# A change to a kernel

A Trainium2 kernel in Tile. Each change is traced through the code before it is run; then its result is given, and at the end why.

## The inputs

From the reference program:

~~~python
D_MODEL = 1024
BATCH = 1
SEQ = 256
DEPTH = 1
DEC_BATCH = 1
DEC_SEQ = 2048
PAST_LEN = 128
GRID_W = 64
WIN_ROWS = 8
WIN_COLS = 16
NA_HEADS = 8
NA_HEAD_DIM = D_MODEL // 16
NA_WIDTH = NA_HEADS * NA_HEAD_DIM
F_GROUPS = 8
F_GROUP_DIM = D_MODEL // 16
F_WIDTH = F_GROUPS * F_GROUP_DIM
MIX_WIDTH = NA_WIDTH + F_WIDTH
IN_WIDTH = 4 * NA_WIDTH + 2 * F_WIDTH
Q_BLOCK_COLS = 16
N_COL_BLOCKS = GRID_W // Q_BLOCK_COLS
K_SLAB_COLS = 2 * Q_BLOCK_COLS
RMS_EPS = 1e-6
NEG_INF = -1e30
kernel_name = 'hybrid_na_fourier_encoder'
_drawn_inputs = setup_inputs
def setup_inputs(seed: int = 0) -> dict:
    key = jax.random.key(seed)
    ks = jax.random.split(key, 12)
    f32 = jnp.float32
    nrm = lambda k, shp: jax.random.normal(k, shp, f32)
    return {
        'x_prompt': nrm(ks[0], (BATCH, SEQ, D_MODEL)),
        'x_sample': nrm(ks[1], (DEC_BATCH, DEC_SEQ, D_MODEL)),
        'w_in': nrm(ks[2], (DEPTH, D_MODEL, IN_WIDTH)) * D_MODEL ** -0.5,
        'rpb': nrm(ks[3], (DEPTH, NA_HEADS, 2 * WIN_ROWS - 1, 2 * WIN_COLS - 1)) * 0.5,
        'w_fourier': nrm(ks[4], (DEPTH, F_WIDTH, F_WIDTH)) * F_WIDTH ** -0.5,
        'b_fourier': nrm(ks[5], (DEPTH, F_WIDTH)) * 0.01,
        'g_pre': 1.0 + 0.1 * nrm(ks[6], (DEPTH, D_MODEL)),
        'g_na': 1.0 + 0.1 * nrm(ks[7], (DEPTH, NA_WIDTH)),
        'g_f': 1.0 + 0.1 * nrm(ks[8], (DEPTH, F_WIDTH)),
        'w_out': nrm(ks[9], (DEPTH, MIX_WIDTH, D_MODEL)) * MIX_WIDTH ** -0.5,
        'g_post': 1.0 + 0.1 * nrm(ks[10], (DEPTH, D_MODEL)),
    }
def setup_inputs(seed=0):
    import zlib
    import numpy as np
    out = dict(_drawn_inputs(seed))
    spreads = {}
    factors = {'b_fourier': 7.811}
    for name, (base, spread) in spreads.items():
        noise = np.random.default_rng([zlib.crc32(name.encode()), seed]).standard_normal(out[name].shape)
        drawn = base * np.exp(spread * noise) if base else spread * noise
        out[name] = __import__('jax').numpy.asarray(drawn.astype(out[name].dtype))
    for name, factor in factors.items():
        out[name] = (out[name] * factor).astype(out[name].dtype)
    return out
~~~

## The kernel

This version passes the check below.

~~~python
from collections import deque
from contextlib import ExitStack
import numpy as np
import concourse.bacc as bacc
import concourse.bass as bass
import concourse.tile as tile
from concourse import mybir
from concourse.bass_utils import run_bass_kernel_spmd
F32 = mybir.dt.float32
F32R = mybir.dt.float32r
I32 = mybir.dt.int32
AF = mybir.ActivationFunctionType
ALU = mybir.AluOpType
PSUM = bass.MemoryType.PSUM
DRAM = bass.MemoryType.DRAM
TP, TS = 256, 2048
T = TP + TS
D = 1024
KC = 8
NA = 512
EPS = 1e-6
BIG = 1e30
NCOL = 1154
NG = 9
ORDER = [0, 1, 8, 2, 3, 4, 5, 6, 7]
LAG = 3
FS = 9
FN = 5
YB = 3
FR = 4
AS = 12
AR = 14
WS0 = 1
WB = 2
EB = 4
MEND = 108
MAN = {mybir.EngineType.Activation, mybir.EngineType.DVE, mybir.EngineType.Pool, mybir.EngineType.SP}
def constants():
    c = {}
    c["ident"] = np.eye(128, dtype=np.float32)
    n1 = np.arange(128)
    f1 = np.zeros((128, 128))
    for k1 in range(64):
        f1[:, 2 * k1] = np.cos(2 * np.pi * ((k1 * n1) % 128) / 128)
        f1[:, 2 * k1 + 1] = np.sin(2 * np.pi * ((k1 * n1) % 128) / 128) if k1 else (-1.0) ** n1
    c["f1"] = f1
    nrm = 1.0 / np.sqrt(2048 * 64)
    n2 = np.arange(16)
    d = np.zeros((128, 16, 128))
    for g in range(16):
        for kl in range(4):
            k1 = 4 * g + kl
            for k2 in range(16):
                if k1:
                    k = k1 + 128 * k2
                elif k2 < 8:
                    k = 128 * k2
                else:
                    k = 64 + 128 * (k2 - 8)
                co = np.cos(2 * np.pi * ((n2 * k) % 2048) / 2048) * nrm
                si = np.sin(2 * np.pi * ((n2 * k) % 2048) / 2048) * nrm
                ca = k2 * 4 + kl
                cb = 64 + ca
                r0 = (kl * 2) * 16 + n2
                r1 = (kl * 2 + 1) * 16 + n2
                if k1:
                    d[r0, g, ca] = co
                    d[r1, g, ca] = -si
                    d[r0, g, cb] = si
                    d[r1, g, cb] = co
                else:
                    r = r0 if k2 < 8 else r1
                    d[r, g, ca] = co
                    d[r, g, cb] = si
    c["d2"] = d
    dn = np.zeros((128, 2))
    dn[:16, 0] = ((-1.0) ** n2) * nrm
    c["dnyq"] = dn
    n = np.arange(256)[:, None]
    k = np.arange(129)[None, :]
    ang = 2 * np.pi * ((n * k) % 256) / 256
    f256 = np.concatenate([np.cos(ang), np.sin(ang)], axis=1) / np.sqrt(256 * 64)
    c["f256"] = f256.reshape(2, 128, 258).transpose(1, 0, 2)
    j = np.arange(64)
    a64 = 2 * np.pi * ((j[:, None] * j[None, :]) % 64) / 64
    cs = np.zeros((128, 2, 128))
    for b in range(2):
        s = slice(64 * b, 64 * b + 64)
        cs[s, 0, s] = np.cos(a64)
        cs[s, 1, s] = np.sin(a64)
    c["cs"] = cs
    cm = np.zeros((128, 2, 40))
    for p in range(128):
        cc = 31 - p % 32
        for b in range(2):
            qc = 32 * b + cc
            ws = min(max(qc - 8, 0), 48)
            kc = 24 * b + np.arange(40)
            cm[p, b] = np.where((kc >= ws) & (kc < ws + 16), 0.0, BIG)
    c["cmask"] = cm.reshape(128, 80)
    rm = np.zeros((128, 11))
    for p in range(128):
        rr = p // 32
        i = np.arange(11)
        rm[p] = np.where((i - rr >= 0) & (i - rr < 8), 0.0, BIG)
    c["rmask"] = rm
    return {k: np.ascontiguousarray(v.astype(np.float32)) for k, v in c.items()}
def layout(inp):
    a = {}
    x = np.concatenate([inp["x_prompt"].reshape(TP, D), inp["x_sample"].reshape(TS, D)], 0)
    a["xn"] = x
    a["xt"] = x.reshape(18, 128, KC, 128).transpose(0, 3, 2, 1)
    w = inp["w_in"][0].reshape(KC, 128, 6, 512)
    q, k, v, za, u, zf = [w[:, :, i] for i in range(6)]
    a["wvu"] = np.stack([m[:, :, h * 256:(h + 1) * 256].reshape(2, 4, 128, 256).transpose(0, 2, 1, 3)
                         for m in (v, u) for h in range(2)])
    a["wz"] = np.stack([m[:, :, h * 128:(h + 1) * 128].transpose(1, 0, 2) for m in (zf, za, k, q) for h in range(4)])
    rpb = inp["rpb"][0]
    rp = np.zeros((4, 8, 12, 79), rpb.dtype)
    for rr in range(4):
        rp[rr, :, :, 24:55] = rpb[:, 3 - rr:15 - rr, :]
    a["rp"] = rp.reshape(4, 96, 79)
    a["wf"] = inp["w_fourier"][0].reshape(4, 128, 512).transpose(1, 0, 2)
    a["bf"] = inp["b_fourier"][0].reshape(4, 128).T
    a["gpre"] = inp["g_pre"][0].reshape(KC, 128).T
    a["gmix"] = np.concatenate([inp["g_na"][0], inp["g_f"][0]]).reshape(8, 128).T
    a["wo"] = inp["w_out"][0].reshape(2, 4, 128, D)
    a["gpost"] = inp["g_post"][0].reshape(1, D)
    return {k: np.ascontiguousarray(v) for k, v in a.items()}
def pbc(ap, n=128):
    return bass.AP(tensor=ap.tensor, offset=ap.offset, ap=[[0, n]] + [list(d) for d in ap.ap[1:]])
def newton(nc, y, s, t):
    if y.shape[-1] == 1:
        nc.vector.scalar_tensor_tensor(out=t, in0=y, scalar=s, in1=y, op0=ALU.mult, op1=ALU.mult)
    else:
        nc.vector.tensor_tensor(out=t, in0=y, in1=y, op=ALU.mult)
        nc.vector.tensor_tensor(out=t, in0=t, in1=s, op=ALU.mult)
    nc.vector.tensor_scalar(t, t, -0.5, 1.5, ALU.mult, ALU.add)
def rsqrt_act(nc, pool, dst, ssum, n, scale):
    s = pool.tile([128, n], F32, tag="rs", name="rs")
    nc.vector.tensor_scalar(s, ssum, scale, EPS, ALU.mult, ALU.add)
    y = pool.tile([128, n], F32, tag="ry", name="ry")
    nc.scalar.activation(y, s, AF.Sqrt)
    nc.vector.reciprocal(y, y)
    t = pool.tile([128, n], F32, tag="rt", name="rt")
    newton(nc, y, s, t)
    nc.vector.tensor_tensor(out=dst, in0=y, in1=t, op=ALU.mult)
def rsqrt_dve(nc, pool, dst, ssum, n, scale):
    s = pool.tile([128, n], F32, tag="ds", name="ds")
    nc.vector.tensor_scalar(s, ssum, scale, EPS, ALU.mult, ALU.add)
    i = pool.tile([128, n], I32, tag="di", name="di")
    nc.vector.tensor_scalar(i, s.bitcast(I32), 1, None, ALU.logical_shift_right)
    nc.vector.tensor_scalar(i, i, -1, 0x5F3759DF, ALU.mult, ALU.add)
    y = i.bitcast(F32)
    t = pool.tile([128, n], F32, tag="dt", name="dt")
    for k in range(3):
        newton(nc, y, s, t)
        o = dst if k == 2 else pool.tile([128, n], F32, tag="dy%d" % k, name="dy")
        nc.vector.tensor_tensor(out=o, in0=y, in1=t, op=ALU.mult)
        y = o
def mm3(nc, out, lh, ll, rh, rl, first, last):
    nc.tensor.matmul(out, lh, rh, start=first, stop=False)
    nc.tensor.matmul(out, lh, rl, start=False, stop=False)
    nc.tensor.matmul(out, ll, rh, start=False, stop=last)
def build(tc, A, O):
    nc = tc.nc
    es = ExitStack()
    es.enter_context(tc.manual_schedule(engines={mybir.EngineType.PE}))
    cst = es.enter_context(tc.tile_pool(name="cst", bufs=1))
    dr = es.enter_context(tc.tile_pool(name="dr", bufs=1, space=DRAM))
    qD = dr.tile([4, 2, 64, 2, T], F32, name="qD")
    kD = dr.tile([4, 2, 64, 2, T], F32, name="kD")
    vD = dr.tile([2, 36, 32, 512], F32, name="vD")
    zD = dr.tile([2, 512, T], F32, name="zD")
    ZD = dr.tile([128, 16, 512], F32, name="ZD")
    uD = dr.tile([TP, 512], F32, name="uD")
    invD = dr.tile([1, T], F32, name="invD")
    sD = dr.tile([1, T], F32, name="sD")
    oD = dr.tile([T, D], F32, name="oD")
    yD = dr.tile([2, 4, 128, T], F32, name="yD")
    woD = dr.tile([2, 2, 4, 128, D], F32, name="woD")
    ident = cst.tile([128, 128], F32, name="ident")
    ones = cst.tile([128, 1], F32, name="ones")
    nc.vector.memset(ones, 1.0)
    gpre = cst.tile([128, KC], F32, name="gpre")
    gpq = cst.tile([128, KC], F32, name="gpq")
    gmix = cst.tile([128, KC], F32, name="gmix")
    bfs = cst.tile([128, 4], F32, name="bfs")
    invt = cst.tile([128, 18], F32, name="invt")
    invu = cst.tile([128, 16], F32, name="invu")
    invf = cst.tile([128, 18], F32, name="invf")
    inva = cst.tile([128, 18], F32, name="inva")
    dnyq = cst.tile([128, 2], F32, name="dnyq")
    cm = cst.tile([128, 2, 40], F32, name="cm")
    rmask = cst.tile([128, 11], F32, name="rmask")
    pf = ExitStack()
    gp = pf.enter_context(tc.tile_pool(name="gp", bufs=NG))
    ph = ExitStack()
    st = ph.enter_context(tc.tile_pool(name="st", bufs=2))
    hp = ph.enter_context(tc.tile_pool(name="hp", bufs=1))
    ps = ph.enter_context(tc.tile_pool(name="psA", bufs=5, space=PSUM))
    hH = hp.tile([128, KC, T], F32R, name="hH")
    hL = hp.tile([128, KC, T], F32R, name="hL")
    inv_bc = hp.tile([128, T], F32, name="inv_bc")
    def gt(shape, dtype, name):
        return gp.tile(shape, dtype, tag="g", name=name)
    def load(shape, src, name):
        t = gt(shape, F32, name)
        nc.sync.dma_start(t, src)
        return t
    def split(raw, shape, g, eng):
        eng.tensor_tensor(out=raw, in0=raw, in1=g.unsqueeze(2).to_broadcast(shape), op=ALU.mult)
        wh = gt(shape, F32R, "wh")
        nc.scalar.copy(wh, raw)
        wl = gt(shape, F32R, "wl")
        nc.vector.tensor_tensor(out=wl, in0=raw, in1=wh.bitcast(F32), op=ALU.subtract)
        return wh, wl
    WS = [128, 4, 256]
    def load_vu(i):
        return [load(WS, A["wvu"][i, j], "wr") for j in range(2)]
    def split_vu(raws, eng):
        return [split(raws[j], WS, gpre[:, 4 * j:4 * j + 4], eng) for j in range(2)]
    def xload(c):
        return load([128, KC, 128], A["xt"][c], "xr")
    raws = [load(WS, A["wvu"][0, 0], "wr")]
    nc.sync.dma_start(gpre, A["gpre"])
    xs = [xload(0)]
    raws.append(load(WS, A["wvu"][0, 1], "wr"))
    xs.append(xload(1))
    w = []
    for j in range(2):
        wh = gt(WS, F32R, "wh")
        wl = gt(WS, F32R, "wl")
        w.append((wh, wl))
    def split0(j):
        wh, wl = w[j]
        for k in range(4):
            g = gpre[:, 4 * j + k:4 * j + k + 1]
            nc.scalar.activation(wh[:, k], raws[j][:, k], AF.Copy, scale=g)
            nc.vector.scalar_tensor_tensor(out=wl[:, k], in0=raws[j][:, k], scalar=g, in1=wh[:, k].bitcast(F32),
                                           op0=ALU.mult, op1=ALU.subtract)
    split0(0)
    def proj_tok(out, cols, w):
        for k in range(KC):
            wh, wl = w[k // 4]
            mm3(nc, out, hH[:, k, cols], hL[:, k, cols], wh[:, k % 4, :], wl[:, k % 4, :], k == 0, k == KC - 1)
    def v_mm(t, w):
        p = ps.tile([128, 256], F32, tag="mm", name="pv")
        proj_tok(p, slice(t * 128, t * 128 + 128), w)
        return p
    def v_out(t, half, p):
        o = st.tile([128, 512], F32, tag="f", name="vo", bufs=3)
        nc.scalar.activation(o[:, :256], p, AF.Copy, scale=invt[:, t:t + 1])
        for r in range(2):
            nc.sync.dma_start(vD[:, 2 * t + r, :, half * 256:half * 256 + 256], o[64 * r:64 * r + 64, :256])
    f1 = st.tile([128, 128], F32, name="f1", bufs=1)
    f1h = st.tile([128, 128], F32R, name="f1h", bufs=1)
    f1l = st.tile([128, 128], F32R, name="f1l", bufs=1)
    for c in range(18):
        cs = slice(c * 128, c * 128 + 128)
        xr = xs[c]
        nc.scalar.copy(hH[:, :, cs], xr)
        (nc.gpsimd if c % 2 else nc.vector).tensor_tensor(out=hL[:, :, cs], in0=xr, in1=hH[:, :, cs].bitcast(F32),
                                                          op=ALU.subtract)
        if c == 0:
            split0(1)
        if True:
            nc.scalar.activation(xr, xr, AF.Square)
        else:
            nc.gpsimd.tensor_tensor(out=xr, in0=xr, in1=xr, op=ALU.mult)
        sq = st.tile([128, 128], F32, tag="sq", name="sq")
        nc.vector.tensor_reduce(out=sq, in_=xr.rearrange("p k t -> p t k"), axis=mybir.AxisListType.X, op=ALU.add)
        if c < 16:
            xs.append(xload(c + 2))
        if c == 16:
            raws = load_vu(1)
        vp = v_mm(c, w)
        if c % 2 == 0:
            psq, vp0 = sq, vp
        else:
            pst = ps.tile([128, 2], F32, tag="st", name="pst", bufs=1)
            nc.tensor.matmul(pst[:, 0:1], psq, ones, start=True, stop=True)
            nc.tensor.matmul(pst[:, 1:2], sq, ones, start=True, stop=True)
            rsqrt_act(nc, st, invt[:, c - 1:c + 1], pst, 2, 1.0 / D)
            v_out(c - 1, 0, vp0)
            v_out(c, 0, vp)
        if c == 7:
            for t, n in ((ident, "ident"), (gmix, "gmix"), (bfs, "bf"), (dnyq, "dnyq"), (rmask, "rmask"), (f1, "f1")):
                nc.sync.dma_start(t, A[n])
            nc.sync.dma_start(cm, A["cmask"].rearrange("p (b x) -> p b x", b=2))
            nc.vector.tensor_scalar(gpq, gpre, -0.125, None, ALU.mult)
            nc.scalar.copy(f1h, f1)
            nc.vector.tensor_tensor(out=f1l, in0=f1, in1=f1h.bitcast(F32), op=ALU.subtract)
    nc.sync.dma_start(invD.rearrange("o (t p) -> p (o t)", p=128), invt)
    nc.sync.dma_start(invu, invD[0:1, TP:].rearrange("o (p n) -> p (o n)", n=16))
    nc.sync.dma_start(inv_bc, pbc(invD[0:1, :]))
    w = split_vu(raws, nc.gpsimd)
    raws = load_vu(2)
    for t in range(18):
        v_out(t, 1, v_mm(t, w))
    pend = []
    def u_stage1(n2, half, uh, ul):
        pz = ps.tile([128, 256], F32, tag="pz", name="pz", bufs=2)
        mm3(nc, pz, f1h, f1l, uh[:, :256], ul[:, :256], True, True)
        z = st.tile([128, 512], F32, tag="f", name="z", bufs=3)
        nc.vector.tensor_copy(z[:, :256], pz)
        nc.sync.dma_start(ZD[:, n2, half * 256:half * 256 + 256], z[:, :256])
    BS = [128, KC, 128]
    for half in range(2):
        w = split_vu(raws, nc.gpsimd)
        if half == 0:
            raws = load_vu(3)
        hs = slice(half * 256, half * 256 + 256)
        for t in range(2):
            p = ps.tile([128, 256], F32, tag="mm", name="pu")
            proj_tok(p, slice(t * 128, t * 128 + 128), w)
            o = st.tile([128, 512], F32, tag="f", name="uo", bufs=3)
            nc.scalar.activation(o[:, :256], p, AF.Copy, scale=invt[:, t:t + 1])
            nc.sync.dma_start(uD[t * 128:t * 128 + 128, hs], o[:, :256])
        for n2 in range(16):
            p = ps.tile([128, 256], F32, tag="mm", name="pu")
            proj_tok(p, slice(TP + n2, T, 16), w)
            uf = st.tile([128, 512], F32, tag="f", name="uf", bufs=3)
            nc.scalar.activation(uf[:, :256], p, AF.Copy, scale=invu[:, n2:n2 + 1])
            uh = st.tile([128, 512], F32R, tag="fh", name="uh", bufs=2)
            nc.scalar.copy(uh[:, :256], uf[:, :256])
            ul = st.tile([128, 256], F32R, tag="ul", name="ul", bufs=1)
            nc.vector.tensor_tensor(out=ul, in0=uf[:, :256], in1=uh[:, :256].bitcast(F32), op=ALU.subtract)
            if pend:
                u_stage1(*pend.pop())
            pend.append((n2, half, uh, ul))
        if half == 1:
            nraw = load(BS, A["wz"][0], "wr")
            nw = split(nraw, BS, gpre, nc.gpsimd)
    u_stage1(*pend.pop())
    CH = [slice(0, 256)] + [slice(TP + 512 * i, TP + 512 * i + 512) for i in range(4)]
    for b in range(16):
        kind, blk = divmod(b, 4)
        wh, wl = nw
        if b < 15:
            nw = split(load(BS, A["wz"][b + 1], "wr"), BS, gpq if b + 1 >= 12 else gpre, nc.gpsimd)
        hf, c = divmod(b // 2, 4)
        if b % 2 == 0:
            wraw = load([128, D], A["wo"][hf, c], "wr")
        else:
            g = gmix[:, hf * 4 + c:hf * 4 + c + 1]
            oh = gt([128, D], F32R, "wh")
            nc.scalar.activation(oh, wraw, AF.Copy, scale=g)
            ol = gt([128, D], F32R, "wl")
            nc.vector.scalar_tensor_tensor(out=ol, in0=wraw, scalar=g, in1=oh.bitcast(F32), op0=ALU.mult,
                                           op1=ALU.subtract)
            nc.sync.dma_start(woD[hf, 0, c], oh.bitcast(F32))
            nc.sync.dma_start(woD[hf, 1, c], ol.bitcast(F32))
        rows = slice(blk * 128, blk * 128 + 128)
        for cs in CH:
            n = cs.stop - cs.start
            p = ps.tile([128, 512], F32, tag="mm", name="pz")
            for k in range(KC):
                mm3(nc, p[:, :n], wh[:, k, :], wl[:, k, :], hH[:, k, cs], hL[:, k, cs], k == 0, k == KC - 1)
            f = st.tile([128, 512], F32, tag="f", name="f", bufs=3)
            if kind < 3:
                nc.vector.tensor_tensor(out=f[:, :n], in0=p[:, :n], in1=inv_bc[:, cs], op=ALU.mult)
            else:
                nat = lambda a, i: a.rearrange("p (a r b c) -> p a r b c", r=4, b=2, c=32)[:, :, :, i, :]
                for i in range(2):
                    nc.vector.tensor_tensor(
                        out=f[:, :n].rearrange("p (a b r c) -> p a b r c", b=2, r=4, c=32)[:, :, i, :, ::-1],
                        in0=nat(p[:, :n], i), in1=nat(inv_bc[:, cs], i), op=ALU.mult)
            if kind < 2:
                nc.scalar.activation(f[:, :n], f[:, :n], AF.Silu)
                nc.sync.dma_start(zD[kind, rows, cs], f[:, :n])
            else:
                dst = kD if kind == 2 else qD
                fh = st.tile([128, 512], F32R, tag="fh", name="fh", bufs=2)
                nc.scalar.copy(fh[:, :n], f[:, :n])
                nc.gpsimd.tensor_tensor(out=f[:, :n].bitcast(F32R), in0=f[:, :n], in1=fh[:, :n].bitcast(F32),
                                        op=ALU.subtract)
                for i, src in enumerate((fh[:, :n].bitcast(F32), f[:, :n])):
                    nc.sync.dma_start(dst[blk, i, :, :, cs].rearrange("d h t -> h d t"), src)
    def load_z(gq):
        r = []
        for j in range(2):
            z = gt([128, 2, 512], F32, "zg")
            for i in range(2):
                g8 = (gq * 4 + 2 * j + i) * 8
                nc.sync.dma_start(z[:, i, :], ZD[g8:g8 + 8].rearrange("o n c -> (o n) c"))
            r += [z[:, 0, :], z[:, 1, :]]
        return r
    def load_d(j):
        return load([128, 8, 128], A["d2"][:, 8 * j:8 * j + 8, :], "d2")
    zgs = [load_z(0)]
    d2 = [load_d(0)]
    zgs.append(load_z(1))
    d2.append(load_d(1))
    ph.close()
    kp0 = es.enter_context(tc.tile_pool(name="kp0", bufs=1, side="right"))
    tp = es.enter_context(tc.tile_pool(name="tp", bufs=1, side="right"))
    jl = es.enter_context(tc.tile_pool(name="jl", bufs=3, side="right"))
    pq_ = ExitStack()
    sqp = pq_.enter_context(tc.tile_pool(name="sqp", bufs=1, side="right"))
    sqs = sqp.tile([128, T], F32, name="sqs")
    ab = pf.enter_context(tc.tile_pool(name="ab", bufs=1))
    pss = es.enter_context(tc.tile_pool(name="psS", bufs=2, space=PSUM))
    ptb = [pss.tile([128, 512], F32, name=f"ptb{i}", bufs=1) for i in range(2)]
    for x in ptb:
        nc.vector.memset(x, 0.0)
    p2 = ExitStack()
    ps = p2.enter_context(tc.tile_pool(name="psF", bufs=3, space=PSUM))
    pg = ExitStack()
    sm = pg.enter_context(tc.tile_pool(name="smF", bufs=1))
    f256 = sm.tile([128, 2, 258], F32, name="f256")
    nc.sync.dma_start(f256, A["f256"])
    up = sm.tile([128, 2, 512], F32, name="up")
    nc.sync.dma_start(up, uD.rearrange("(t p) c -> p t c", p=128))
    cs2 = sm.tile([128, 2, 128], F32, name="cs2")
    nc.sync.dma_start(cs2, A["cs"])
    wf = sm.tile([128, 4, 512], F32, name="wf")
    nc.sync.dma_start(wf, A["wf"])
    AB = []
    for c in range(4):
        th = ab.tile([128, 2, NCOL], F32R, name=f"abh{c}")
        tl = ab.tile([128, 2, NCOL], F32R, name=f"abl{c}")
        AB.append((th, tl))
    def split_ps(dh, dl, src):
        nc.scalar.copy(dh, src)
        nc.vector.tensor_tensor(out=dl, in0=src, in1=dh.bitcast(F32), op=ALU.subtract)
    def stage2(gq, zg, c):
        th, tl = AB[c]
        p = ps.tile([128, 4, 128], F32, tag="b", name="pab")
        for g in range(4):
            nc.tensor.matmul(p[:, g, :], zg[g][:, c * 128:c * 128 + 128], d2[gq // 2][:, (gq % 2) * 4 + g, :],
                             start=True, stop=True)
        for m in range(2):
            src = p[:, :, m * 64:m * 64 + 64].rearrange("p g (k l) -> p g k l", l=4)
            v = lambda a: a[:, m, :1024].rearrange("p (k q g l) -> p q g k l", k=16, q=4, g=4)[:, gq]
            split_ps(v(th), v(tl), src)
        if gq == 0:
            p = ps.tile([128, 2], F32, tag="a", name="pny")
            nc.tensor.matmul(p, zg[0][:, c * 128:c * 128 + 128], dnyq, start=True, stop=True)
            split_ps(th[:, :, 1024:1025], tl[:, :, 1024:1025], p.unsqueeze(2))
        if gq == 2:
            p = ps.tile([128, 2, 129], F32, tag="a", name="pup")
            for t in range(2):
                nc.tensor.matmul(p.rearrange("p m n -> p (m n)"), up[:, t, c * 128:c * 128 + 128], f256[:, t, :],
                                 start=t == 0, stop=t == 1)
            split_ps(th[:, :, 1025:1154], tl[:, :, 1025:1154], p)
    PQ = []
    def pq(m):
        th, tl = [], []
        for c in range(4):
            if c % 2 == 0:
                h = gt([128, 2, 512], F32R, "pqh")
                l = gt([128, 2, 512], F32R, "pql")
            p = ps.tile([128, 512], F32, tag="a", name="ppq")
            nc.tensor.matmul(p, cs2[:, m, :], wf[:, c, :], start=True, stop=True)
            split_ps(h[:, c % 2, :], l[:, c % 2, :], p)
            th.append(h[:, c % 2, :])
            tl.append(l[:, c % 2, :])
        PQ.append((th, tl))
    for gq in range(4):
        for c in range(4):
            stage2(gq, zgs[gq], c)
        if gq < 2:
            zgs.append(load_z(gq + 2))
        if gq == 2:
            pq(0)
    pq(1)
    pg.close()
    p2.close()
    pss = es.enter_context(tc.tile_pool(name="psS2", bufs=2, space=PSUM))
    ps = pf.enter_context(tc.tile_pool(name="psY", bufs=2, space=PSUM))
    def load_k(pool, pr, nq=4):
        kk, jobs = [], []
        n = 2 * T // nq
        for i in range(2):
            t = pool.tile([128, 2, T], F32R, tag="k%d" % i, name="kt")
            kk.append(t.rearrange("p h (r c) -> p h r c", c=64))
            for q in range(nq):
                src = kD[pr, i].rearrange("d h t -> d (h t)")[:, q * n:q * n + n]
                src = bass.AP(tensor=src.tensor, offset=src.offset, ap=[[0, 2]] + [list(x) for x in src.ap])
                dst = t.rearrange("p h t -> p (h t)")[:, q * n:q * n + n].bitcast(F32)
                jobs.append((dst, src))
        return kk, jobs
    def load_t(pr):
        tt = tp.tile([128, 2, 2, 480], F32, tag="tt", name="tt")
        jobs = []
        R = A["rp"]
        for b in range(2):
            for rr in range(4):
                src = bass.AP(tensor=R.tensor, offset=R.offset + (rr * 96 + pr * 24) * 79 + (8 if b == 0 else 0),
                              ap=[[1, 32], [79, 24], [1, 40]])
                jobs.append((tt[32 * rr:32 * rr + 32, b].rearrange("p h (i x) -> p (h i) x", x=40), src))
        return tt, jobs
    def mask_t(tt, b, h):
        v = tt[:, b, h].rearrange("p (i x) -> p i x", x=40)
        nc.gpsimd.tensor_tensor(out=v, in0=cm[:, b].unsqueeze(1).to_broadcast([128, 12, 40]), in1=v,
                                op=ALU.subtract)
    def mask_i(ti, tt, b, h):
        nc.gpsimd.tensor_tensor(out=ti[:, b, h].rearrange("p (i x) -> p i x", x=40),
                                in0=tt[:, b, h, :440].rearrange("p (i x) -> p i x", x=40),
                                in1=rmask.unsqueeze(2).to_broadcast([128, 11, 40]), op=ALU.add)
    vmain = {}
    def get_v(pr, key):
        if (pr, key) not in vmain:
            t = jl.tile([128, 2, 128], F32, tag="vm", name="vm", bufs=6)
            blk = key % 9
            nc.sync.dma_start(t, vD[:, 4 * blk:4 * blk + 4, :, pr * 128:pr * 128 + 128]
                              .rearrange("b r c e -> (r c) b e"))
            vmain[pr, key] = t
        return vmain[pr, key]
    def units_of(pr):
        units = []
        for rb in ORDER:
            if rb == 0:
                g = dict(k0=0, nr=4, t0=4, blks=[0])
            elif rb == 1:
                g = dict(k0=4, nr=8, t0=4, blks=[1, 2])
            elif rb == 8:
                g = dict(k0=28, nr=8, t0=0, blks=[7 + 9, 8 + 9])
            else:
                g = dict(k0=4 * rb - 4, nr=11, t0=0, blks=[rb - 1, rb, rb + 1])
            g["rb"] = rb
            g["pr"] = pr
            for b in range(2):
                for h in range(2):
                    units.append((g, b, h))
        return units
    def prep(g):
        rb, pr = g["rb"], g["pr"]
        cs = slice(pr * 128, pr * 128 + 128)
        ts = slice(rb * 256, rb * 256 + 256)
        q = jl.tile([128, 2, 256], F32R, tag="q", name="q", bufs=3)
        nc.sync.dma_start(q.bitcast(F32), qD[pr, :, :, :, ts].rearrange("i d h t -> (i d) h t"))
        g["q"] = q
        g["v"] = [get_v(pr, x) for x in g["blks"]]
        ve = jl.tile([88, 2, 128], F32, tag="ve", name="ve", bufs=3)
        for b in range(2):
            c0 = 0 if b == 0 else 24
            nc.sync.dma_start(ve[:8 * g["nr"], b, :], vD[1 - b, g["k0"]:g["k0"] + g["nr"], c0:c0 + 8, cs])
        g["ve"] = ve
        za = jl.tile([128, 256], F32, tag="za", name="za", bufs=3)
        nc.sync.dma_start(za, zD[1, cs, ts])
        g["za"] = za
    U = [units_of(pr) for pr in range(4)]
    knext, jobs = load_k(kp0, 0, 2)
    for d, x in jobs:
        nc.sync.dma_start(d, x)
    ttn, jobs = load_t(0)
    tin = tp.tile([128, 2, 2, 440], F32, tag="ti", name="ti")
    for d, x in jobs:
        nc.sync.dma_start(d, x)
    for b in range(2):
        for h in range(2):
            mask_t(ttn, b, h)
            mask_i(tin, ttn, b, h)
    prep(U[0][0][0])
    prep(U[0][4][0])
    pg = ExitStack()
    sm = pg.enter_context(tc.tile_pool(name="smY", bufs=2))
    sqy = pq_.enter_context(tc.tile_pool(name="sqy", bufs=1, side="right"))
    m0 = sm.tile([128, 1], F32, name="m0", bufs=1)
    for e in range(4):
        Y = sqy.tile([128, T], F32, tag="Y", name="Y", bufs=1)
        for ti in range(3):
            n = 386 if ti == 2 else 384
            cs = slice(384 * ti, 384 * ti + n)
            p1 = ps.tile([128, 512], F32, tag="a", name="py1")
            p2 = ps.tile([128, 512], F32, tag="b", name="py2")
            es_ = slice(e * 128, e * 128 + 128)
            for m, p in ((0, p1), (1, p2)):
                for c in range(4):
                    mm3(nc, p[:, :n], PQ[m][0][c][:, es_], PQ[m][1][c][:, es_],
                        AB[c][0][:, m, cs], AB[c][1][:, m, cs], c == 0, c == 3)
            t1 = sm.tile([128, 386], F32, tag="t1", name="t1", bufs=3)
            nc.scalar.activation(t1[:, :n], p1[:, :n], AF.Identity, bias=bfs[:, e:e + 1])
            if e == 0 and ti == 0:
                nc.scalar.activation(m0, t1[:, 0:1], AF.Exp, scale=0.0)
            def comb(out, sl, op, view=None):
                a, b = t1[:, sl], p2[:, sl]
                if view is not None:
                    a, b = view(a), view(b)
                nc.vector.tensor_tensor(out=out, in0=a, in1=b, op=op)
            nk = 4 if ti == 2 else 6
            k20 = 6 * ti
            v3 = lambda a: a.rearrange("p (k l) -> p k l", l=64)
            l0 = 1 if ti else 0
            Y3 = Y[:, TP:].rearrange("p (k l) -> p k l", l=128)
            comb(Y3[:, k20:k20 + nk, l0:64], slice(0, nk * 64), ALU.subtract, lambda a: v3(a)[:, :, l0:64])
            kend = 15 - k20 - nk
            comb(Y3[:, 15 - k20:kend if kend >= 0 else None:-1, 127:64:-1], slice(0, nk * 64), ALU.add,
                 lambda a: v3(a)[:, :, 1:64])
            Yt = Y[:, TP:].rearrange("p (k l) -> p k l", l=64)
            col = lambda a: a.rearrange("p (k l) -> p k l", l=64)[:, :, 0:1]
            if ti == 0:
                comb(Yt[:, 30:20:-2, 0:1], slice(64, 384), ALU.add, col)
            elif ti == 1:
                comb(Yt[:, 12:16:2, 0:1], slice(0, 128), ALU.subtract, col)
                comb(Yt[:, 20:16:-2, 0:1], slice(0, 128), ALU.add, col)
                comb(Yt[:, 1:9:2, 0:1], slice(128, 384), ALU.subtract, col)
                comb(Yt[:, 31:23:-2, 0:1], slice(128, 384), ALU.add, col)
            else:
                comb(Yt[:, 9:17:2, 0:1], slice(0, 256), ALU.subtract, col)
                comb(Yt[:, 23:15:-2, 0:1], slice(0, 256), ALU.add, col)
                comb(Y[:, TP + 1024:TP + 1025], slice(256, 257), ALU.subtract)
                comb(Y[:, 0:129], slice(257, 386), ALU.subtract)
                comb(Y[:, 255:128:-1], slice(258, 385), ALU.add)
        nc.sync.dma_start(yD[1, e], Y)
        for i in range(3):
            ts = slice(i * 768, i * 768 + 768)
            if e == 0:
                nc.scalar.activation(sqs[:, ts], Y[:, ts], AF.Square)
            elif e < 3:
                sq = sm.tile([128, 768], F32, tag="sqf", name="sqf", bufs=2)
                nc.scalar.activation(sq, Y[:, ts], AF.Square)
                nc.gpsimd.tensor_tensor(out=sqs[:, ts], in0=sqs[:, ts], in1=sq, op=ALU.add)
    pg.close()
    pf.close()
    ET = mybir.EngineType
    order = ExitStack()
    order.enter_context(tc.manual_schedule(engines=MAN))
    pt = ExitStack()
    jp = pt.enter_context(tc.tile_pool(name="jp", bufs=2))
    sm = pt.enter_context(tc.tile_pool(name="smA", bufs=2))
    ps = pt.enter_context(tc.tile_pool(name="psT", bufs=1, space=PSUM))
    ysq = sm.tile([128, T], F32, name="ysq", bufs=1)
    wo1 = sm.tile([128, 2, 4, D], F32R, name="wo1", bufs=1)
    gpb = sm.tile([128, D], F32, name="gpb", bufs=1)
    def f_norm(j):
        if j == 0:
            fn.append(ps.tile([128, 128], F32, tag="pv", name="pna", bufs=2))
        for t in range(6 * j, 6 * j + 6):
            for x, y in enumerate((sqs, Y)):
                nc.tensor.matmul(fn[0][:, t:t + 1], y[:, t * 128:t * 128 + 128], ones, start=x == 0, stop=x == 1)
        if j == 2:
            rsq_ops(invf, fn[0][:, :18], 18, 1.0 / 512, None)
    tiles = [{"t": t, "half": 1} for t in range(18)]
    tiles += [{"t": 2 * rb + j, "half": 0} for rb in ORDER for j in range(2)]
    for a, b in zip(tiles, tiles[1:]):
        a["next"], b["prev"] = b, a
    def ys_load(d):
        t, half = d["t"], d["half"]
        ts = slice(t * 128, t * 128 + 128)
        n = 4 if half else 3
        d["raw"] = sm.tile([128, 4, 128], F32, tag="yr", name="yr")
        nc.sync.dma_start(d["raw"][:, :n], yD[half, :n, :, ts].rearrange("c p t -> p c t"))
        if half:
            d["z"] = sm.tile([128, 4, 128], F32, tag="yz", name="yz", bufs=1)
            nc.sync.dma_start(d["z"], zD[0, :, ts].rearrange("(c p) t -> p c t", p=128))
    def ys_mul(d):
        if d["half"]:
            nc.gpsimd.tensor_tensor(out=d["raw"], in0=d["raw"], in1=d["z"], op=ALU.mult)
    def ys_split(d):
        n = 4 if d["half"] else 3
        h = sm.tile([128, 4, 128], F32R, tag="yh", name="yh")
        l = sm.tile([128, 4, 128], F32R, tag="yl", name="yl")
        d["h"], d["l"] = h, l
        nc.scalar.copy(h[:, :n], d["raw"][:, :n])
        nc.vector.tensor_tensor(out=l[:, :n], in0=d["raw"][:, :n], in1=h[:, :n].bitcast(F32), op=ALU.subtract)
        if "last" in d:
            ys_last(d)
    def ys_last(d):
        h, l, src = d["h"], d["l"], d["last"]
        nc.scalar.copy(h[:, 3], src)
        nc.vector.tensor_tensor(out=l[:, 3], in0=src, in1=h[:, 3].bitcast(F32), op=ALU.subtract)
    def ox_load(d):
        t = d["t"]
        tr = slice(t * 128, t * 128 + 128)
        d["of"] = sm.tile([128, D], F32, tag="of", name="of2")
        nc.sync.dma_start(d["of"], oD[tr, :])
        d["xt"] = sm.tile([128, D], F32, tag="xt", name="xt")
        nc.sync.dma_start(d["xt"], A["xn"][tr, :])
    def f_evac(d, n, p):
        t = d["t"]
        if n == 0:
            d["o"] = sm.tile([128, D], F32, tag="xt", name="ofs")
        o = d["o"]
        ns = slice(n * 512, n * 512 + 512)
        if n:
            nc.scalar.activation(o[:, ns], p, AF.Copy, scale=invf[:, t:t + 1])
            nc.sync.dma_start(oD[t * 128:t * 128 + 128, :], o)
        else:
            nc.vector.tensor_scalar(o[:, ns], p, invf[:, t:t + 1], None, ALU.mult)
    def a_norm(rb):
        p = ps.tile([128, 128], F32, tag="pv", name="pna", bufs=2)
        for j in range(2):
            t = 2 * rb + j
            nc.tensor.matmul(p[:, j:j + 1], ysq[:, t * 128:t * 128 + 128], ones, start=True, stop=True)
        rsq_ops(inva[:, 2 * rb:2 * rb + 2], p[:, :2], 2, 1.0 / 512, None)
        dq.append(lambda: normed.add(rb))
    def a_evac(d, n, p):
        t = d["t"]
        tr = slice(t * 128, t * 128 + 128)
        if n == 0:
            d["sa"] = sm.tile([128, 4], F32, tag="sa", name="sa")
        of, xt, sa = d["of"], d["xt"], d["sa"]
        ns = slice(n * 512, n * 512 + 512)
        nc.vector.scalar_tensor_tensor(out=of[:, ns], in0=p, scalar=inva[:, t:t + 1], in1=of[:, ns],
                                       op0=ALU.mult, op1=ALU.add)
        jk = sm.tile([128, 512], F32, tag="jk", name="jk", bufs=1)
        nc.scalar.activation(jk, of[:, ns], AF.Square, accum_out=sa[:, n:n + 1])
        nc.gpsimd.tensor_tensor(out=of[:, ns], in0=of[:, ns], in1=gpb[:, ns], op=ALU.mult)
        if n == 0:
            d["open"] = True
            dq.append(lambda: nc.vector.tensor_scalar(sa[:, 2:3], sa[:, 0:1], 1.0 / D, EPS, ALU.mult, ALU.add))
        else:
            rsq_ops(sa[:, 3:4], sa[:, 1:2], 1, 1.0 / D, sa[:, 2:3])
            for x in range(2):
                dq.append(lambda x=x: a_out(d, x))
    def a_out(d, x):
        t = d["t"]
        tr = slice(t * 128, t * 128 + 128)
        of, xt, sa = d["of"], d["xt"], d["sa"]
        ns = slice(512 * x, 512 * x + 512)
        if True:
            nc.vector.scalar_tensor_tensor(out=xt[:, ns], in0=of[:, ns], scalar=sa[:, 3:4], in1=xt[:, ns],
                                           op0=ALU.mult, op1=ALU.add)
            nc.sync.dma_start(O["yo"][tr, ns], xt[:, ns])
        if x:
            del d["open"]
    fq = deque((d, n) for d in tiles for n in range(2))
    cur = []
    dq = deque()
    normed = set()
    fn = []
    an = []
    def dstep(k=2):
        while k and dq:
            dq.popleft()()
            k -= 1
    def rsq_ops(dst, ssum, n, scale, add):
        V = nc.vector
        c = {}
        def first():
            c["s"] = sm.tile([128, n], F32, tag="ds%d" % n, name="ds")
            c["i"] = sm.tile([128, n], I32, tag="di%d" % n, name="di")
            c["t"] = sm.tile([128, n], F32, tag="dt%d" % n, name="dt")
            c["y"] = c["i"].bitcast(F32)
            if n == 1:
                V.scalar_tensor_tensor(out=c["s"], in0=ssum, scalar=scale, in1=add, op0=ALU.mult, op1=ALU.add)
            else:
                V.tensor_scalar(c["s"], ssum, scale, EPS, ALU.mult, ALU.add)
        def half_step(k):
            y, s, t = c["y"], c["s"], c["t"]
            if k == 0:
                if n == 1:
                    V.scalar_tensor_tensor(out=t, in0=y, scalar=s, in1=y, op0=ALU.mult, op1=ALU.mult)
                else:
                    V.tensor_tensor(out=t, in0=y, in1=y, op=ALU.mult)
            elif k == 1:
                V.tensor_tensor(out=t, in0=t, in1=s, op=ALU.mult)
            elif k == 2:
                V.tensor_scalar(t, t, -0.5, 1.5, ALU.mult, ALU.add)
            else:
                o = dst if k == 4 else sm.tile([128, n], F32, tag="dy%d" % n, name="dy")
                V.tensor_tensor(out=o, in0=y, in1=t, op=ALU.mult)
                c["y"] = o
        if n == 1:
            dq.append(first)
        else:
            first()
        dq.append(lambda: V.tensor_scalar(c["i"], c["s"].bitcast(I32), 1, None, ALU.logical_shift_right))
        dq.append(lambda: V.tensor_scalar(c["i"], c["i"], -1, 0x5F3759DF, ALU.mult, ALU.add))
        for r in range(3):
            for k in (0, 2, 3 + (r == 2)) if n == 1 else (0, 1, 2, 3 + (r == 2)):
                dq.append(lambda k=k: half_step(k))
    def fill(k):
        while k > 0:
            if not cur:
                if not fq:
                    return
                d, n = fq[0]
                if n == 0 and not d["half"] and "last" not in d:
                    return
                fq.popleft()
                e = d.get("next")
                if n == 0 and e:
                    ys_mul(e)
                    if "next" in e:
                        ys_load(e["next"])
                elif e:
                    ys_split(e)
                    dstep()
                    if not e["half"]:
                        while "open" in d["prev"]:
                            dstep()
                        ox_load(e)
                cur.append([d, n, 0, ps.tile([128, 512], F32, tag="po", name="po", bufs=2)])
            d, n, j, p = cur[0]
            half, t = d["half"], d["t"]
            ns = slice(n * 512, n * 512 + 512)
            c, x = divmod(j, 3)
            wh, wl = WO[half]
            lh = d["l"] if x == 2 else d["h"]
            rh = wl if x == 1 else wh
            nc.tensor.matmul(p, lh[:, c], rh[:, c, ns], start=j == 0, stop=j == 11)
            k -= 1
            cur[0][2] += 1
            if j == 11:
                cur.pop()
                while not half and t // 2 not in normed:
                    dstep()
                (f_evac if half else a_evac)(d, n, p)
    cnt = [0]
    def scores(u):
        g, b, h = u["g"], u["b"], u["h"]
        nr = g["nr"]
        n = nr * 40
        kh, kl = KK[u["pr"]]
        s = pss.tile([128, 440], F32, tag="s", name="s", bufs=2)
        ql = g["q"][:, h, 128 * b:128 * b + 128]
        ks = (slice(None), h, slice(g["k0"], g["k0"] + nr), slice(24 * b, 24 * b + 40))
        nc.tensor.matmul(s[:, :n], ql, kh[ks], start=True, stop=False)
        nc.tensor.matmul(s[:, :n], ql, kl[ks], start=False, stop=True)
        w = jp.tile([128, 440], F32, tag="w", name="w", bufs=WB)
        m = jp.tile([128, 4], F32, tag="m", name="m", bufs=4)
        tv = TI[u["pr"]][:, b, h, :] if nr == 11 else TT[u["pr"]][:, b, h, g["t0"] * 40:g["t0"] * 40 + n]
        nc.vector.tensor_tensor_reduce(out=w[:, :n], in0=s[:, :n], in1=tv, scale=1.0, scalar=3.0e38,
                                       op0=ALU.add, op1=ALU.min, accum_out=m[:, 0:1])
        dstep()
        nc.scalar.activation(w[:, :n], w[:, :n], AF.Exp, bias=m[:, 0:1], scale=-1.0, accum_out=m[:, 1:2])
        u["w"], u["m"] = w, m
    def soft(u):
        w, m, nr = u["w"], u["m"], u["g"]["nr"]
        n = nr * 40
        nc.vector.reciprocal(m[:, 2:3], m[:, 1:2])
        dstep()
        e = jp.tile([128, 440], F32, tag="e", name="e", bufs=EB)
        w3 = w[:, :n].rearrange("p (i x) -> p i x", x=40)
        nm = nr * 32
        x0, xe = (0, 32) if u["b"] == 0 else (8, 0)
        nc.gpsimd.tensor_scalar(e[:, :nm].rearrange("p (i x) -> p i x", x=32), w3[:, :, x0:x0 + 32],
                                m[:, 2:3], 1.0, ALU.mult, ALU.mult)
        nc.gpsimd.tensor_scalar(e[:, nm:n].rearrange("p (i x) -> p i x", x=8), w3[:, :, xe:xe + 8],
                                m[:, 2:3], 1.0, ALU.mult, ALU.mult)
        u["e"] = e
    def chunks(g):
        nr = g["nr"]
        res = []
        for j, v in enumerate(g["v"]):
            res.append((128 * j, min(128, nr * 32 - 128 * j), v))
        res.append((nr * 32, nr * 8, g["ve"]))
        return res
    def transp(u):
        p = ptb[cnt[0] % 2]
        ch = chunks(u["g"])
        for j, (c0, nk, v) in enumerate(ch):
            nc.tensor.transpose(p[:nk, j * 128:j * 128 + 128], u["e"][:, c0:c0 + nk], ident)
        o = jp.tile([128, 512], F32, tag="pt", name="pt", bufs=4)
        n = len(ch) * 128
        if cnt[0] % 2 or (u["pr"] == 3 and cnt[0] % 8):
            nc.scalar.copy(o[:, :n], p[:, :n])
        else:
            nc.vector.tensor_copy(o[:, :n], p[:, :n])
        dstep()
        cnt[0] += 1
        u["pt"] = o
    def pv(u0, u1):
        g, b, pr = u1["g"], u1["b"], u1["pr"]
        p = ps.tile([128, 128], F32, tag="pv", name="pv", bufs=2)
        ch = chunks(g)
        for j, (c0, nk, v) in enumerate(ch):
            for h, u in ((0, u0), (1, u1)):
                hs = slice(64 * h, 64 * h + 64)
                nc.tensor.matmul(p[hs, :], v[:nk, b, hs], u["pt"][:nk, j * 128:j * 128 + 128],
                                 start=j == 0, stop=j == len(ch) - 1)
        rb = g["rb"]
        r3 = lambda a: a.rearrange("p (r c) -> p r c", c=64)[:, :, 32 * b:32 * b + 32]
        ts = slice(rb * 256, rb * 256 + 256)
        p3 = p.rearrange("p (r c) -> p r c", c=32)[:, :, ::-1]
        if b == 0:
            g["y"] = jp.tile([128, 256], F32, tag="y", name="y", bufs=YB)
        nc.vector.tensor_tensor(out=r3(g["y"]), in0=p3, in1=r3(g["za"]), op=ALU.mult)
        dstep()
        if pr == 0:
            nc.scalar.activation(r3(ysq[:, ts]), p3, AF.Square)
        else:
            sq = jp.tile([128, 4, 32], F32, tag="sqa", name="sqa", bufs=2)
            nc.scalar.activation(sq, p3, AF.Square)
            nc.gpsimd.tensor_tensor(out=r3(ysq[:, ts]), in0=r3(ysq[:, ts]), in1=sq, op=ALU.add)
        if b == 1:
            if pr < 3:
                nc.sync.dma_start(yD[0, pr, :, ts], g["y"])
            else:
                for d in tiles[18:]:
                    if d["t"] // 2 == rb:
                        d["last"] = g["y"][:, (d["t"] % 2) * 128:(d["t"] % 2) * 128 + 128]
                        if "h" in d:
                            ys_last(d)
                an.append(rb)
    UU = [dict(pr=pr, g=g, b=b, h=h) for pr in range(4) for g, b, h in U[pr]]
    NU = len(UU) // 4
    WO = {1: (wo1[:, 0], wo1[:, 1])}
    KK = {0: knext}
    TT, TI = {0: ttn}, {0: tin}
    jobs, tjobs = [], []
    for s in range(len(UU) + LAG + 2):
        pr, i = divmod(s, NU)
        if s < len(UU):
            u = UU[s]
            if s + 8 < len(UU) and u["b"] == 0 and u["h"] == 0:
                prep(UU[s + 8]["g"])
        if pr < 3:
            if i == (9 if pr == 0 else 4):
                if pr == 0:
                    pq_.close()
                    kp1 = pt.enter_context(tc.tile_pool(name="kp1", bufs=1, side="right"))
                KK[pr + 1], jobs = load_k(kp0 if pr % 2 else kp1, pr + 1, 8)
            if jobs and (i % 2 == 1 or pr == 0 and i in (10, 12)):
                nc.sync.dma_start(*jobs.pop(0))
            if i == 13:
                TT[pr + 1], tjobs = load_t(pr + 1)
            if tjobs and i % 2 == 0:
                nc.sync.dma_start(*tjobs.pop(0))
        if pr == 0 and WS0 <= i < WS0 + 4:
            for x in range(2):
                nc.sync.dma_start(wo1[:, x, i - WS0].bitcast(F32), woD[1, x, i - WS0])
        if s == 0:
            ys_load(tiles[0])
        if s == FS - 2:
            ys_mul(tiles[0])
            ys_load(tiles[1])
        if s == FS - 1:
            ys_split(tiles[0])
        if s == MEND:
            order.close()
        if s == 3 * NU:
            kt = [kp0.tile([128, 2, T], F32R, tag="k%d" % x, name="kt") for x in range(2)]
            WO[0] = [k.rearrange("p h t -> p (h t)")[:, :4 * D].rearrange("p (c n) -> p c n", c=4) for k in kt]
            nc.sync.dma_start(gpb, pbc(A["gpost"]))
        if pr == 3 and i < 4:
            for x in range(2):
                nc.sync.dma_start(WO[0][x][:, i].bitcast(F32), woD[0, x, i])
        if s < len(UU):
            scores(u)
        if 0 < s <= len(UU):
            soft(UU[s - 1])
        if pr == 0 and FN - 4 <= i < FN - 1:
            ts = slice((i + 4 - FN) * 768, (i + 5 - FN) * 768)
            nc.scalar.activation(Y[:, ts], Y[:, ts], AF.Square)
        if pr == 0 and FN <= i < FN + 3:
            f_norm(i - FN)
        if an:
            a_norm(an.pop())
        if s >= FS:
            fill(FR if s < 3 * NU + AS else AR)
        j = s - LAG
        if 0 <= j < len(UU):
            transp(UU[j])
        j = s - LAG - 1
        if 0 <= j < len(UU) and UU[j]["h"] == 1:
            pv(UU[j - 1], UU[j])
        if s == FS:
            dstep(99)
        if pr < 3 and 31 <= i < 35:
            mask_t(TT[pr + 1], (i - 31) // 2, (i - 31) % 2)
        if 0 < pr < 4 and i in (2, 4, 6, 8):
            if i == 2:
                TI[pr] = tp.tile([128, 2, 2, 440], F32, tag="ti", name="ti")
            x = i // 2 - 1
            mask_i(TI[pr], TT[pr], x // 2, x % 2)
    if an:
        a_norm(an.pop())
    while fq or cur:
        fill(12)
    dstep(99)
    pt.close()
    es.close()
def kernel(**inputs):
    arrays = {**layout({k: np.asarray(v) for k, v in inputs.items()}), **constants()}
    nc = bacc.Bacc("TRN2", target_bir_lowering=False, num_devices=1)
    A = {k: nc.dram_tensor(k, v.shape, mybir.dt.from_np(v.dtype), kind="ExternalInput").ap()
         for k, v in arrays.items()}
    O = {"yo": nc.dram_tensor("yo", (T, D), F32, kind="ExternalOutput").ap()}
    with tile.TileContext(nc) as tc:
        build(tc, A, O)
    r = run_bass_kernel_spmd(nc, [arrays], core_ids=[0])
    y = np.asarray(r.results[0]["yo"])
    return y[:TP].reshape(1, TP, D), y[TP:].reshape(1, TS, D)
~~~

## The check

Each version is built for the chip and then run in the instruction-level simulator with its race detector on. The run must end, and the outputs must be finite and agree with the reference within bounds. A version can fail by a data race, a semaphore race, a deadlock, NaN or inf, wrong values, a read of memory that it has not written, or a refusal by the build. The simulator fills memory that was never written with NaN and refuses most reads of bytes that still belong to an earlier tile. Tile gives a tile its slot at its first write; tiles of one tag take their slots in the order in which the code first writes them, while other ready work may be reordered; a deadlock over slots is found when the kernel is built. The race detector takes semaphore waits and drains, with what follows from them, as order. Queue order serves between TensorE's matmuls and transposes, except in the row-tile case below; on another engine it does not order a compute instruction's write after an earlier compute instruction's read, whatever the distance. It also counts as data races, when nothing orders them, two engines on one PSUM bank and 32-partition quadrant, reads included; two matmuls from different row tiles of one tiling mode into one bank and quadrant; and two Pool instructions in which different Q7 cores both read or both write the same 16 partitions, the cores being counted from each operand's start partition. A wait on an engine's compute instruction covers its earlier compute instructions. Most reads of SBUF or PSUM bytes last written under another tensor's name are refused, padding included.

## Change 1, to the kernel above

~~~diff
--- before.py
+++ after.py
@@ -25,13 +25,14 @@
 ORDER = [0, 1, 8, 2, 3, 4, 5, 6, 7]
 LAG = 3
 FS = 9
-FN = 5
+FN = 8
 YB = 3
 FR = 4
 AS = 12
 AR = 14
 WS0 = 1
-WB = 2
+PB = 3
+WB = 3
 EB = 4
 MEND = 108
 MAN = {mybir.EngineType.Activation, mybir.EngineType.DVE, mybir.EngineType.Pool, mybir.EngineType.SP}
@@ -629,8 +630,7 @@
         if j == 0:
             fn.append(ps.tile([128, 128], F32, tag="pv", name="pna", bufs=2))
         for t in range(6 * j, 6 * j + 6):
-            for x, y in enumerate((sqs, Y)):
-                nc.tensor.matmul(fn[0][:, t:t + 1], y[:, t * 128:t * 128 + 128], ones, start=x == 0, stop=x == 1)
+            nc.tensor.matmul(fn[0][:, t:t + 1], sqs[:, t * 128:t * 128 + 128], ones, start=True, stop=True)
         if j == 2:
             rsq_ops(invf, fn[0][:, :18], 18, 1.0 / 512, None)
     tiles = [{"t": t, "half": 1} for t in range(18)]
@@ -845,7 +845,7 @@
         ch = chunks(u["g"])
         for j, (c0, nk, v) in enumerate(ch):
             nc.tensor.transpose(p[:nk, j * 128:j * 128 + 128], u["e"][:, c0:c0 + nk], ident)
-        o = jp.tile([128, 512], F32, tag="pt", name="pt", bufs=4)
+        o = jp.tile([128, 512], F32, tag="pt", name="pt", bufs=PB)
         n = len(ch) * 128
         if cnt[0] % 2 or (u["pr"] == 3 and cnt[0] % 8):
             nc.scalar.copy(o[:, :n], p[:, :n])
@@ -900,12 +900,12 @@
             if s + 8 < len(UU) and u["b"] == 0 and u["h"] == 0:
                 prep(UU[s + 8]["g"])
         if pr < 3:
-            if i == (9 if pr == 0 else 4):
+            if i == (FN + 3 if pr == 0 else 4):
                 if pr == 0:
                     pq_.close()
                     kp1 = pt.enter_context(tc.tile_pool(name="kp1", bufs=1, side="right"))
                 KK[pr + 1], jobs = load_k(kp0 if pr % 2 else kp1, pr + 1, 8)
-            if jobs and (i % 2 == 1 or pr == 0 and i in (10, 12)):
+            if jobs and (i % 2 == 1 or pr == 0 and i > 20):
                 nc.sync.dma_start(*jobs.pop(0))
             if i == 13:
                 TT[pr + 1], tjobs = load_t(pr + 1)
@@ -919,8 +919,6 @@
         if s == FS - 2:
             ys_mul(tiles[0])
             ys_load(tiles[1])
-        if s == FS - 1:
-            ys_split(tiles[0])
         if s == MEND:
             order.close()
         if s == 3 * NU:
@@ -934,9 +932,14 @@
             scores(u)
         if 0 < s <= len(UU):
             soft(UU[s - 1])
+        if s == FS - 1:
+            ys_split(tiles[0])
         if pr == 0 and FN - 4 <= i < FN - 1:
             ts = slice((i + 4 - FN) * 768, (i + 5 - FN) * 768)
             nc.scalar.activation(Y[:, ts], Y[:, ts], AF.Square)
+        if pr == 0 and FN - 3 <= i < FN:
+            ts = slice((i + 3 - FN) * 768, (i + 4 - FN) * 768)
+            nc.vector.tensor_tensor(out=sqs[:, ts], in0=sqs[:, ts], in1=Y[:, ts], op=ALU.add)
         if pr == 0 and FN <= i < FN + 3:
             f_norm(i - FN)
         if an:
@@ -949,7 +952,7 @@
         j = s - LAG - 1
         if 0 <= j < len(UU) and UU[j]["h"] == 1:
             pv(UU[j - 1], UU[j])
-        if s == FS:
+        if s == FN + 3:
             dstep(99)
         if pr < 3 and 31 <= i < 35:
             mask_t(TT[pr + 1], (i - 31) // 2, (i - 31) % 2)
~~~

### Trace

1. The hunks in order:
 - Constants: FN 5→8, PB=3 added, WB 2→3.
 - `f_norm`: one matmul per column t from `sqs` alone, into the "pv" tile `fn[0]`.
 - `transp`: tag "pt" goes from 4 slots to PB.
 - Pair 0 `pq_.close()`, `kp1` opening and `load_k`: i == 9 becomes i == 11. Extra job pops move from i in (10, 12) to even i > 20.
 - `ys_split(tiles[0])`: still at s = 8, now after `soft`.
 - A DVE add `sqs += Y` in thirds at i = 5, 6, 7. The ACT squares of Y fall at i = 4, 5, 6.
 - `dstep(99)`: s == FS = 9 becomes s == FN + 3 = 11.

2. Slots first. A "pt" tile is written by `transp(j)` at s = j+3. `pv` on a pair reads its two tiles at s = j+4 for the odd member j. At an even j, tiles j-2 and j-1 are still pending and j is the third. Tile j-3 belongs to the previous pair, whose `pv` was already issued at the preceding s. For odd j only j-1 is pending. Three slots are enough. "w" gains 440·4 = 1760 B and "pt" loses 2048 B per partition, so the pool shrinks by 288 B.

3. Is the new add in step with its operands? The square at i uses third (i+4-8), so i = 4 gives 0, 5 gives 1 and 6 gives 2. The add at i uses (i+3-8): 5 gives 0, 6 gives 1, 7 gives 2. Each third is therefore squared one trip before it is added. `sqs` was filled for e = 0..2 by the ACT square and the Pool adds, and Y was written whole for e = 3. The sum of all four squares reaches `sqs` before `f_norm(0)` at i = 8. Both inputs are fp32 SBUF tiles over all 128 partitions, starting at partition 0, which is legal on VectorE. ACT to DVE and DVE to PE are ordered by the semaphores Tile generates, since the accesses are traced in that order.

4. Does the "pv" tag hold? `pv` runs when j = s-4 is odd: s = 5, 7, 9, 11. The tag is first written by pv at s = 5 (slot 0), pv at s = 7 (slot 1), fn at s = 8 (slot 0, released after s = 5), pv at s = 9 (slot 1) and pv at s = 11. The last use of `fn[0]` is `first()` inside `rsq_ops`, run immediately at s = 10 because n = 18. So the s = 11 tile only waits on something already issued. No cycle forms here. The 18 matmuls write disjoint columns of one bank from full-height operands, each with start=True. As the Trainium skill's page on PSUM has it, `first_mm` clears bits and not data, so completed columns stay.

5. Does closing `pq_` at s = 11 free memory in use? The last reader of `sqs` is `f_norm(2)` at s = 10, and the last reader of Y is the add at s = 7. `kp1` is opened after both in the code, so the releases precede it. The 16 jobs pop at odd i from 11 to 35 (13 trips) and even i from 22 to 34 (7 trips), 20 chances in all, so all are issued before s = 36. That closes.

6. `ys_split(tiles[0])` at s = 8 still precedes the first `fill` at s = 9, and its `raw` was loaded at s = 0 and multiplied at s = 7. It closes.

7. The moved `dstep(99)`: is `invf` written before it is read? The writer is the end of the queue from `rsq_ops(invf, fn[0][:, :18], 18, ...)`, at `half_step` with k = 4, `o = dst`. The call is now in `f_norm(2)` at s = 10. It runs `first()` at once and queues the shift, the multiply-add and three rounds of four half steps, 2 + 12 = 14 entries. The write to `invf` is entry 14.

8. The reader is `f_evac`: `nc.vector.tensor_scalar(o[:, ns], p, invf[:, t:t + 1], ...)`. `fill(FR)` with FR = 4 begins at s = 9: matmuls j = 0..3. At s = 10, j = 4..7. At s = 11, j = 8..11, and j == 11 pops `cur` and calls `f_evac(tiles[0], 0, p)` inside that same `fill`. `while not half and ...` does not drain the queue, since half is 1.

9. Pops between the two:
 - s = 10, `fill`: `cur` is not empty, so the branch with `dstep()` is not entered. 0 pops.
 - s = 10, `transp(UU[7])`: `dstep()` pops 2, total 2.
 - s = 10, `pv`: j = 6 has h = 0, so it does not run.
 - s = 11, `scores`: 2 more, total 4.
 - s = 11, `soft`: 2 more, total 6.
 - s = 11, `fill(4)` reaches `f_evac` with 8 of 14 entries still queued.
 `dstep(99)` at s == 11 stands after `pv`, at the end of the body, and comes too late.

10. Could other code have written `invf` earlier, or reordering rescue the read? `invf` is a `cst` tile whose only writer is this entry; no memset or DMA names it. Tile derives its dependencies from traced order, so the later write becomes a write after the read and cannot supply the value. DVE and ACT are also on a manual schedule, so program order stands. In the old version, `f_norm(2)` at i = 7 and `dstep(99)` at s = 9 both preceded the evacuation at s = 11, which agrees with its passing.

11. Forecast: the certain fault is the read of `invf[:, 0:1]` at s = 11 before any write to that tile. It occurs on every schedule and is met early. It is a read of never-written memory; a NaN reaching `oD` would only be its consequence. The remaining places close.

Verdict before the run: it reads memory that it has not written, or goes out of bounds (chance of passing: 3 in 100).

### Result

The version read memory that it had not written, or went out of bounds.

~~~text
RuntimeError: Attempt to read data for sbuf tensor invf_82 (id: 14) accessed memory that's uninitialized
~~~

## Trying a fix

Steps 7 to 9 found this fault: the message's uninitialized `invf_82` (id 14) is the `invf` tile, read by `f_evac` with entries still queued. The repair drains `dq` at the end of trip 10, after `f_norm(2)` and before the fill of trip 11.

~~~diff
--- before.py
+++ after.py
@@ -953,5 +953,5 @@
         if 0 <= j < len(UU) and UU[j]["h"] == 1:
             pv(UU[j - 1], UU[j])
-        if s == FN + 3:
+        if s == FN + 2:
             dstep(99)
         if pr < 3 and 31 <= i < 35:
~~~

With FN = 8 the drain runs at s = 10. `transp` pops 2 of the 14 entries and `dstep(99)` the other 12, so `invf` is written before `f_evac` at s = 11. No tile, slot or byte is added. The risk is a second fault behind the first, in the later `kp1` loads or the three "pt" slots; the counts in steps 2 and 5 hold, so that weighs little. Chance of passing: 90 in 100.

The patched version passed the check.

The pass confirms that a drain at the end of s = 10 puts the write of `invf` before its first reader; the patched version was not run on a chip. The patch cures the fault and keeps every other line of the change. It gives up only the spread of 12 small VectorE steps into trip 11. The other hunks passed together, so none is proven alone.

## Why change 1 failed

Deciding rule: memory must be written before a VectorE instruction reads it, and Tile derives its dependencies from traced order, so by itself it does not order a read behind a write traced after it. A write still waiting in `dq` has not been traced at all.

Before the change, `f_norm(2)` at i = 7 and `dstep(99)` at s = 9 both preceded the evacuation at s = 11. The change moved both, and put the drain behind `fill` in the very trip of the first read.

A chip would be harmed: by the code, the first 512 columns of tile 0 would be scaled by leftover SBUF contents. That is not run.

The trace in hindsight. Steps 7 to 9 decided it, and their counts hold on recount.

Step 2 has one false phrase. For even j it says tile j-3's `pv` "was already issued at the preceding s". That `pv` runs at s = (j-3)+4 = j+1, while `transp(j)` runs at s = j+3, two trips later. The conclusion that three slots suffice is unaffected.

The patched version keeps the "pt" and "w" slot counts, the new `sqs` add and the closing of `pq_` at i = 11, so its pass settles those doubts for the check.

To carry over. When a change moves the code that queues deferred instructions, their pops or their first reader, count the queue's entries and pops up to that reader. The entry that writes the data must be popped before the code issues the reader, in an earlier loop trip or earlier in the same one; entries behind it may stay queued.
